# A change to a kernel

A Trainium2 kernel in raw Bass. Each change is traced through the code before it is run; then its result is given, and at the end why.

## The inputs

From the reference program:

~~~python
D_MODEL = 1024
BATCH = 1
SEQ = 256
DEPTH = 1
N_META = 16
LEAD = 128
N_PAD = LEAD - N_META
M_HEADS = 4
M_HEAD_DIM = D_MODEL // M_HEADS
M_INNER = M_HEADS * M_HEAD_DIM
CONV_W = 4
CHUNK = 64
F_BIAS_LO = 3.0
F_BIAS_HI = 6.0
A_HEADS = 8
A_HEAD_DIM = D_MODEL // (2 * A_HEADS)
A_VDIM = 2 * A_HEAD_DIM
A_INNER = A_HEADS * A_VDIM
Q_BLOCK = 128
N_EXPERTS = 16
N_GROUPS = 4
EXPERTS_PER_GROUP = N_EXPERTS // N_GROUPS
TOP_K = 2
D_EXPERT = D_MODEL
DN_ALPHA = (2 * DEPTH) ** 0.25
DN_BETA = (8 * DEPTH) ** -0.25
LN_EPS = 1e-5
NEG = -1e30
SPLITS = (M_INNER, M_INNER, M_HEADS, M_HEADS, A_INNER, A_INNER, A_INNER, D_MODEL, D_MODEL)
D_IN = 7176
kernel_name = 'hybrid_mlstm_diffattn_groupmoe_block'
~~~

The reference program's inputs, by name, type and shape:

~~~text
x: float32 [1, 256, 1024]
meta_tokens: float32 [16, 1024]
ln_in_g: float32 [1024]
ln_in_b: float32 [1024]
w_in: float32 [1, 1024, 7176]
conv_w: float32 [1, 4, 1024]
conv_b: float32 [1, 1024]
wq_m: float32 [1, 4, 256, 256]
wk_m: float32 [1, 4, 256, 256]
wv_m: float32 [1, 4, 256, 256]
b_i: float32 [1, 4]
b_f: float32 [1, 4]
m_norm_g: float32 [1, 1024]
lam_q1: float32 [1, 64]
lam_k1: float32 [1, 64]
lam_q2: float32 [1, 64]
lam_k2: float32 [1, 64]
a_norm_g: float32 [1, 128]
w_branch_m: float32 [1, 1024, 1024]
w_branch_a: float32 [1, 1024, 1024]
w_out: float32 [1, 1024, 1024]
ln1_g: float32 [1, 1024]
ln1_b: float32 [1, 1024]
ln2_g: float32 [1, 1024]
ln2_b: float32 [1, 1024]
w_router: float32 [1024, 16]
router_bias: float32 [16]
w_gate_e: float32 [1, 16, 1024, 1024]
w_up_e: float32 [1, 16, 1024, 1024]
w_down_e: float32 [1, 16, 1024, 1024]
~~~

## The kernel

This version passes the check below. Parts that the changes do not touch are left out, as marked.

~~~python
import math
from contextlib import ExitStack
import concourse.bass as bass
from concourse import mybir
F32 = mybir.dt.float32
F32R = mybir.dt.float32r
I32 = mybir.dt.int32
BF16 = mybir.dt.bfloat16
ALU = mybir.AluOpType
ACT = mybir.ActivationFunctionType
AX = mybir.AxisListType
P = 128
D = 1024
KB = D // P
META = 16
T = 256
S = META + T
TT = T // P
STILES = ((0, P), (P, P), (2 * P, META))
MH, MD = 4, 256
AH, AD, AV = 8, 64, 128
CONV = 4
NE, NG, EPG = 16, 4, 4
SLOTS = 64
MAXBLK = T // SLOTS
UNITS = NE + 2 * T // SLOTS + 2
D_IN = 7176
ALPHA = 2.0 ** 0.25
LAM_INIT = 0.8 - 0.6 * math.exp(-0.3 * 0)
EPS = 1e-5
BIG = 1e30
TINY = 1.2e-38
XM, OG, KA, QA, VA, GA, GB, WM, WA = range(9)
COLUMN = {XM: 0, OG: 1024, QA: 2056, KA: 3080, VA: 4104, GA: 5128, GB: 6152}
MATRICES = [XM, OG, "heads", KA, QA, VA, GA, GB, WM, WA, "out"]
PIECES = 2 * KB
NBUF = 4
OUT_BASE = PIECES * 9
FIRST_E = len(MATRICES)
LAP = [(FIRST_E + j) // 3 - ((FIRST_E + j) % 3 == MATRICES.index("heads") % 3) for j in range(3)]
ESLOT = [(FIRST_E + j) % 3 for j in range(3)]
def slot_of(section):
    return MATRICES.index(section) % 3
def lap_of(section):
    m, heads = MATRICES.index(section), MATRICES.index("heads")
    return m // 3 + 1 - (m > heads and m % 3 == heads % 3)
# ... lines 47 to 49 left out
    def __init__(self, eng, sem):
        self.eng, self.sem, self.n, self.base = eng, sem, 0, 0
    def __call__(self, ins):
        self.n += 1
        return ins.then_inc(self.sem, 1)
    def settle(self):
        self.eng.wait_ge(self.sem, self.base + self.n)
def build(ctx, nc, x, meta, ln_in_g, ln_in_b, w_in, conv_w, conv_b, wq, wk, wv, b_i, b_f, m_norm_g,
# ... lines 58 to 60 left out
    def bytes_of(shape, dt):
        n = 2 if dt == BF16 else 4
        for d in shape[1:]:
            n *= d
        return n
    def perm(name, shape, dt=F32):
        t = nc.alloc_sbuf_tensor_at(name, shape, dt, offset=top[0])
        top[0] += (bytes_of(shape, dt) + 31) // 32 * 32
        return t
# ... lines 70 to 72 left out
    wlo = perm("wlo", [P, NBUF, 4 * P], F32R)
    ident = perm("ident", [P, P])
    ident_b = perm("ident_b", [P, P], BF16)
    late_b = perm("late_b", [P, P], BF16)
    ahead_b = perm("ahead_b", [P, P], BF16)
    before_b = perm("before_b", [P, P], BF16)
    one = perm("one", [P, 1])
    one_b = perm("one_b", [P, 1], BF16)
    first = perm("first", [P, EPG, EPG])
    crow = perm("crow", [81, P])
    gain4 = perm("gain4", [P, 2, 4])
    bias4 = perm("bias4", [P, 2, 4])
    rout_b = perm("rout_b", [P, NE])
    nmr = perm("nmr", [P, TT])
    slotno = perm("slotno", [P, 2, SLOTS])
    sel_at = top[0]
    sel = perm("sel", [MH, MH, P])
    boff = perm("boff", [P, MAXBLK])
    minus_half = perm("minus_half", [P, 2 * AH])
    rank16 = perm("rank16", [P, NE])
    unitno = perm("unitno", [1, UNITS])
    chan = perm("chan", [P, 81])
    mrow = perm("mrow", [MH, S])
    at_col = perm("at_col", [P, 3, MH])
    em_col = perm("em_col", [P, TT, MH])
    gate_bias = perm("gate_bias", [MH, 2])
    wr = perm("wr", [P, KB, NE])
    rbias = perm("rbias", [P, NE])
    stats = perm("stats", [P, 3, 2, 6])
    mv = perm("mv", [P, 3, 2])
    ve = perm("ve", [P, 3])
    rstd = perm("rstd", [P, 3])
    stats8 = perm("stats8", [P, TT * MH, 6])
    mv8 = perm("mv8", [P, TT * MH, 2])
    ve8 = perm("ve8", [P, TT * MH])
    rstd8 = perm("rstd8", [P, TT * MH])
    den = perm("den", [P, MH, TT])
    rden = perm("rden", [P, MH, TT])
    neglam = perm("neglam", [P, 1])
# ... lines 112 to 117 left out
    AHEAD = 144 + S
    ahead_w = nc.alloc_sbuf_tensor_at("ahead_w", [P, AHEAD], BF16, offset=sel_at)
    work = (top[0] + 63) // 64 * 64
    def at(name, shape, offset, dt=F32):
        return nc.alloc_sbuf_tensor_at(name, shape, dt, offset=work + offset)
# ... lines 123 to 125 left out
    F = 25600
# ... lines 127 to 143 left out
    before = at("before", [P, P], F + 39072)
    SCAN = 2 * P
# ... lines 146 to 158 left out
    ea = at("ea", [P, 2, 2, 416], F + 47424)
    att = at("att", [P, 3 * P], F + 54080)
    junk = at("junk", [P, P], F + 36864)
    ym_hi = at("ym_hi", [P, KB, T], F, F32R)
    ym_lo = at("ym_lo", [P, KB, T], F + 8192, F32R)
    ya_hi = at("ya_hi", [P, KB, T], F + 36864, F32R)
    ya_lo = at("ya_lo", [P, KB, T], F + 45056, F32R)
    sg2 = at("sg2", [P, KB, T], F + 55616)
    merged = at("merged", [P, KB, T], F + 28672)
    mtmp = at("mtmp", [P, 2, T], F + 53248)
    mg_hi = at("mg_hi", [P, KB, T], 0, F32R)
    mg_lo = at("mg_lo", [P, KB, T], 8192, F32R)
    h1 = at("h1", [P, TT, D], F)
    acc = at("acc", [P, TT, D], F + 8192)
    ht = at("ht", [P, KB, T], F + 8192)
    mask_b = at("mask_b", [P, TT, NE], F + 20480, BF16)
    rout_sum = at("rout_sum", [P, 2, NE], F + 38400)
    wr_b = at("wr_b", [P, KB, NE], F + 54080)
    rt = at("rt", [P, 16, TT * NE], split_area - work)
    diag = at("diag", [32 + KB, D], F + 16384)
    xsb = at("xsb", [P, 512], 19456)
    gsig = at("gsig", [P, 512], split_area - work)
    gs = at("gs", [P, 512], split_area + 2048 - work)
    hs = at("hs", [P, 512], split_area + 4096 - work)
    hid = at("hid", [P, 4, 2, SLOTS], split_area + 6144 - work)
    mask = at("mask", [P, TT, NE], F + 20544)
    comb = at("comb", [P, TT, NE], F + 20672)
    slot = at("slot", [P, TT, NE], F + 20800)
    counts = at("counts", [1, NE], F + 20928)
    nblk_f = at("nblk_f", [1, NE], F + 20992)
    ends_f = at("ends_f", [1, 2, 32 + NE], F + 21056)
    blocks = at("blocks", [1, 3, NE], F + 21440, I32)
    unit_of = at("unit_of", [1, 2, UNITS], F + 21632, I32)
    total = at("total", [1, 1], F + 21856, I32)
    table_load = at("table_load", [1, 1], F + 21888)
    unit_f = at("unit_f", [1, 2, UNITS], F + 21920)
    passed = at("passed", [1, UNITS, NE], F + 16384)
    gate_x = at("gate_x", [P, KB, D], F + 31264)
    up_x_left = at("up_x_left", [P, 4, D], 0)
# ... lines 198 to 205 left out
    ps = nc.alloc_psum_tensor("ps", [P, 8, 512], F32)
    turned1 = ps[:, 0:4, :].rearrange("p a (b c) -> p (a b) c", c=T)
    s = Semaphores()
    s.x_in0 = nc.alloc_semaphore("x_in0")
    s.x_in1 = nc.alloc_semaphore("x_in1")
    s.x_in2 = nc.alloc_semaphore("x_in2")
    s.crow_in = nc.alloc_semaphore("crow_in")
    s.rows_in_in = nc.alloc_semaphore("rows_in_in")
    s.gb_in = nc.alloc_semaphore("gb_in")
    s.lam_in = nc.alloc_semaphore("lam_in")
    s.wif_in = nc.alloc_semaphore("wif_in")
    s.wr_in = nc.alloc_semaphore("wr_in")
    s.rb_in = nc.alloc_semaphore("rb_in")
    s.heads_in = nc.alloc_semaphore("heads_in")
    s.rows2_in = nc.alloc_semaphore("rows2_in")
    s.stored = nc.alloc_semaphore("stored")
    s.masks_ready = nc.alloc_semaphore("masks_ready")
    s.consts = nc.alloc_semaphore("consts")
    s.dve = nc.alloc_semaphore("dve")
    s.act = nc.alloc_semaphore("act")
    s.pool = nc.alloc_semaphore("pool")
    s.xn_ready = nc.alloc_semaphore("xn_ready")
    s.var_ready = nc.alloc_semaphore("var_ready")
    s.rstd_ready = nc.alloc_semaphore("rstd_ready")
    s.hres_scaled = nc.alloc_semaphore("hres_scaled")
    s.hres_ready = nc.alloc_semaphore("hres_ready")
    s.rows_t = nc.alloc_semaphore("rows_t")
    s.chan_ready = nc.alloc_semaphore("chan_ready")
    s.ht_t = nc.alloc_semaphore("ht_t")
    s.h_full = nc.alloc_semaphore("h_full")
    s.h_hi = nc.alloc_semaphore("h_hi")
    s.h_lo = nc.alloc_semaphore("h_lo")
    s.wif_split = nc.alloc_semaphore("wif_split")
    s.if_done = nc.alloc_semaphore("if_done")
    s.hi_ready = nc.alloc_semaphore("hi_ready")
    s.lo_ready = nc.alloc_semaphore("lo_ready")
    s.pieces_used = nc.alloc_semaphore("pieces_used")
    s.conv_acc = nc.alloc_semaphore("conv_acc")
    s.conv_sig = nc.alloc_semaphore("conv_sig")
    s.xc_ready = nc.alloc_semaphore("xc_ready")
    s.hp_done = nc.alloc_semaphore("hp_done")
    s.hp_act = nc.alloc_semaphore("hp_act")
    s.ot_t = nc.alloc_semaphore("ot_t")
    s.ot_ready = nc.alloc_semaphore("ot_ready")
    s.gates_ready = nc.alloc_semaphore("gates_ready")
    s.gates_t = nc.alloc_semaphore("gates_t")
    s.aux_ready = nc.alloc_semaphore("aux_ready")
    s.scan_e = nc.alloc_semaphore("scan_e")
    s.scan_l = nc.alloc_semaphore("scan_l")
    s.exp_ready = nc.alloc_semaphore("exp_ready")
    s.mb_done = nc.alloc_semaphore("mb_done")
    s.sc_done = nc.alloc_semaphore("sc_done")
    s.e_done = nc.alloc_semaphore("e_done")
    s.w_done = nc.alloc_semaphore("w_done")
    s.num_done = nc.alloc_semaphore("num_done")
    s.hh_done = nc.alloc_semaphore("hh_done")
    s.var8 = nc.alloc_semaphore("var8")
    s.rstd8_ready = nc.alloc_semaphore("rstd8_ready")
    s.hn_ready = nc.alloc_semaphore("hn_ready")
    s.vm_ones = nc.alloc_semaphore("vm_ones")
    s.sg_ready = nc.alloc_semaphore("sg_ready")
    s.va_t = nc.alloc_semaphore("va_t")
    s.va_ready = nc.alloc_semaphore("va_ready")
    s.lam_sum = nc.alloc_semaphore("lam_sum")
    s.lam_exp = nc.alloc_semaphore("lam_exp")
    s.s_done = nc.alloc_semaphore("s_done")
    s.nmax_done = nc.alloc_semaphore("nmax_done")
    s.exp_done = nc.alloc_semaphore("exp_done")
    s.attn_done = nc.alloc_semaphore("attn_done")
    s.tr_done = nc.alloc_semaphore("tr_done")
    s.at_act = nc.alloc_semaphore("at_act")
    s.at_dve = nc.alloc_semaphore("at_dve")
    s.av_done = nc.alloc_semaphore("av_done")
    s.o_copied = nc.alloc_semaphore("o_copied")
    s.o_squared = nc.alloc_semaphore("o_squared")
    s.vara = nc.alloc_semaphore("vara")
    s.rstda_ready = nc.alloc_semaphore("rstda_ready")
    s.ya_ready = nc.alloc_semaphore("ya_ready")
    s.ym_t = nc.alloc_semaphore("ym_t")
    s.ym_hi_s = nc.alloc_semaphore("ym_hi_s")
    s.ym_lo_s = nc.alloc_semaphore("ym_lo_s")
    s.ya_t = nc.alloc_semaphore("ya_t")
    s.ya_hi_s = nc.alloc_semaphore("ya_hi_s")
    s.ya_lo_s = nc.alloc_semaphore("ya_lo_s")
    s.ym_full = nc.alloc_semaphore("ym_full")
    s.ya_full = nc.alloc_semaphore("ya_full")
    s.merged_s = nc.alloc_semaphore("merged_s")
    s.mg_hi_s = nc.alloc_semaphore("mg_hi_s")
    s.mg_lo_s = nc.alloc_semaphore("mg_lo_s")
    s.resid_done = nc.alloc_semaphore("resid_done")
    s.var1 = nc.alloc_semaphore("var1")
    s.rstd1 = nc.alloc_semaphore("rstd1")
    s.h1_ready = nc.alloc_semaphore("h1_ready")
    s.ht_t1 = nc.alloc_semaphore("ht_t1")
    s.ht_ready = nc.alloc_semaphore("ht_ready")
    s.nmr_ready = nc.alloc_semaphore("nmr_ready")
    s.gain4_in = nc.alloc_semaphore("gain4_in")
    s.rout_in = nc.alloc_semaphore("rout_in")
    s.rout_done = nc.alloc_semaphore("rout_done")
    s.wr_ready = nc.alloc_semaphore("wr_ready")
    s.rows_b = nc.alloc_semaphore("rows_b")
    s.diag_zero = nc.alloc_semaphore("diag_zero")
    s.diag_in = nc.alloc_semaphore("diag_in")
    s.xg_scaled = nc.alloc_semaphore("xg_scaled")
    s.logit_done = nc.alloc_semaphore("logit_done")
    s.router_exp = nc.alloc_semaphore("router_exp")
    s.exp_r = nc.alloc_semaphore("exp_r")
    s.mask_ready = nc.alloc_semaphore("mask_ready")
    s.rank_done = nc.alloc_semaphore("rank_done")
    s.units_ready = nc.alloc_semaphore("units_ready")
    s.pick_ready = nc.alloc_semaphore("pick_ready")
    s.gath_done = nc.alloc_semaphore("gath_done")
    s.xg_ready = nc.alloc_semaphore("xg_ready")
    s.gate_used = nc.alloc_semaphore("gate_used")
    s.up_used = nc.alloc_semaphore("up_used")
    s.down_used = nc.alloc_semaphore("down_used")
    s.xsb_ready = nc.alloc_semaphore("xsb_ready")
    s.xt_done = nc.alloc_semaphore("xt_done")
    s.gsig_ready = nc.alloc_semaphore("gsig_ready")
    s.gs_ready = nc.alloc_semaphore("gs_ready")
    s.hs_ready = nc.alloc_semaphore("hs_ready")
    s.ht_done = nc.alloc_semaphore("ht_done")
    s.hid_ready = nc.alloc_semaphore("hid_ready")
    s.scat_done = nc.alloc_semaphore("scat_done")
    s.acc_added = nc.alloc_semaphore("acc_added")
    s.wpt_t = nc.alloc_semaphore("wpt_t")
    s.wpt_ready = nc.alloc_semaphore("wpt_ready")
    s.z_ready = nc.alloc_semaphore("z_ready")
    s.wpick_ready = nc.alloc_semaphore("wpick_ready")
    s.fin_var = nc.alloc_semaphore("fin_var")
    s.fin_rstd = nc.alloc_semaphore("fin_rstd")
    s.fin_ready = nc.alloc_semaphore("fin_ready")
    raw_in = [[nc.alloc_semaphore(f"raw_in_{a}_{q}") for q in range(4)] for a in range(3)]
    evac = [nc.alloc_semaphore(f"evac_{n}") for n in range(9)]
    gate_x_in = [nc.alloc_semaphore(f"gate_x_in_{half}") for half in range(2)]
    up_x_in = [nc.alloc_semaphore(f"up_x_in_{part}") for part in range(3)]
    VA_BANK = (4, 5, 6, 0, 1, 3)
    B_GATE, B_UP, B_Z, B_GATH, B_HT, B_XT, B_SCAT = 0, 1, 2, 3, 4, 5, (6, 7, 0, 3)
    block = ctx.enter_context(nc.Block())
    def four_rows(w, half):
        return w[512 * half:512 * half + 512, :].rearrange("(p j) c -> p j c", p=P)
    def raw_half(slot_no, half):
        return raw[:, slot_no, 4 * half:4 * half + 4, :]
    def flat(tile):
        return tile.rearrange("p j c -> p (j c)")
    def every_fourth(rows, a):
        return rows.rearrange("p (i b) -> p b i", b=4)[:, a, :]
    def raw_quarter(slot_no, q):
        return raw[:, slot_no, 2 * q:2 * q + 2, :]
    def rows_of(w, q):
        return w[256 * q:256 * q + 256, :].rearrange("(j p) c -> p j c", p=P)
    def piece(section, blk, kh):
        a = slot_of(section)
        return raw[:, a, 4 * kh:4 * kh + 4, bass.ds(blk * P, P)]
    def out_piece(n):
        half, k = divmod(n, KB)
        return raw[:, slot_of("out"), k, 512 * half:512 * half + 512]
    def bank(section, blk_odd):
        return 2 * (section % 2) + blk_odd
    def c_conv(w, blk):
        return chan[:, bass.ds(w * KB + blk, 1)]
    C_CONVB, C_LNG, C_LNB, C_MG, C_AG, C_L1G, C_L1B = 32, 40, 48, 56, 64, 65, 73
    @block.sync
    def _(sp):
# ... lines 370 to 376 left out
        for m, what in enumerate(MATRICES):
# ... lines 378 to 381 left out
            if what == KA:
                sp.dma_start(wr[:], w_router.rearrange("(k p) e -> p k e", p=P)).then_inc(s.wr_in, 16)
                sp.dma_start(rbias[:], router_bias.partition_broadcast(P)).then_inc(s.rb_in, 16)
            if what == "heads":
# ... lines 386 to 389 left out
            if what == "out":
                sp.wait_ge(s.diag_zero, 2)
                for r0, v in ((0, ln1_g), (32, ln1_b)):
                    for k in range(KB):
                        sp.dma_start(diag[r0 + k:r0 + k + 1, P * k:P * k + P], v[0:1, P * k:P * k + P]).then_inc(s.diag_in, 16)
            if what in free:
                kind, done = free[what]
# ... lines 397 to 426 left out
        def expert_rows(w, e, half):
            return w[0, bass.ds(e, 1), 512 * half:512 * half + 512, :].rearrange("e (p j) c -> p (e j) c", p=P)
        def last_block(e):
            return sp.value_load(blocks[0:1, 2, bass.ds(e, 1)], min_val=0, max_val=UNITS)
        def fetch_gate(e, odd):
            last = last_block(e - 2)
            for half in range(2):
                sp.wait_ge(s.gate_used, last * 4 + (2 * half + 2))
                if odd:
                    sp.dma_start(flat(gate_x[:, 4 * half:4 * half + 4, :]), flat(expert_rows(w_gate, e, half))
                                 ).then_inc(gate_x_in[half], 16)
                else:
                    sp.dma_start(flat(raw_half(ESLOT[0], half)), flat(expert_rows(w_gate, e, half))
                                 ).then_inc(raw_in[ESLOT[0]][half], 16)
# ... lines 441 to 453 left out
        def fetch_down(e):
            last = last_block(e - 1)
            for half in range(2):
                sp.wait_ge(s.down_used, last * 4 + (2 * half + 2))
                sp.dma_start(flat(raw_half(ESLOT[2], half)), flat(expert_rows(w_down, e, half))
                             ).then_inc(raw_in[ESLOT[2]][half], 16)
# ... lines 460 to 484 left out
    def _(pool):
        own = Steps(pool, s.pool)
        for t, v in ((ident, 0.0), (late, 0.0), (ahead, 0.0), (before, 1.0), (sel, 0.0), (one, 1.0), (one_b, 1.0), (first, 0.0),
                     (minus_half, -0.5)):
            own(pool.memset(t[:], v))
# ... lines 490 to 524 left out
                                   csig[:, j:j + 1, :], ALU.mult).then_inc(s.xc_ready, 1)
        pool.wait_ge(s.if_done, 1)
        pool.wait_ge(s.xc_ready, KB + 2)
        pool.memset(vm[:, :, :, MD:MD + 1], 1.0).then_inc(s.vm_ones, 1)
        pool.wait_ge(s.hp_done, 28)
        for b in range(2):
            pool.memset(wgt[:, b, 1, 0:112], 0.0).then_inc(s.vm_ones, 1)
            pool.wait_ge(s.vm_ones, 2 + 2 * b)
            pool.memset(wgt[0:META, b, 2, 0:240], 0.0).then_inc(s.vm_ones, 1)
            pool.wait_ge(s.vm_ones, 3 + 2 * b)
        pool.wait_ge(s.mb_done, MH)
        pool.wait_ge(s.masks_ready, 4)
        pool.memset(ahead_w[:], 0.0).then_inc(s.masks_ready, 1)
        pool.wait_ge(s.masks_ready, 5)
        pool.tensor_copy(ahead_w[:, META:META + P], ahead_b[:]).then_inc(s.masks_ready, 1)
        pool.tensor_copy(ahead_w[:, AHEAD - P:AHEAD], ahead_b[:]).then_inc(s.masks_ready, 1)
        pool.wait_ge(s.var8, 1)
        pool.tensor_tensor(rstd8[:], ve8[:], minus_half[:, 0:TT * MH], ALU.pow).then_inc(s.rstd8_ready, 1)
        pool.wait_ge(s.s_done, AH)
        pool.memset(diag[0:KB, :], 0.0).then_inc(s.diag_zero, 1)
        pool.memset(diag[32:32 + KB, :], 0.0).then_inc(s.diag_zero, 1)
        pool.wait_ge(s.diag_zero, 2)
        pool.wait_ge(s.vara, 1)
        pool.tensor_tensor(rstda[:], vea[:], minus_half[:], ALU.pow).then_inc(s.rstda_ready, 1)
        pool.wait_ge(s.var1, 1)
        pool.tensor_tensor(rstd[:, 0:TT], ve[:, 0:TT], minus_half[:, 0:TT], ALU.pow).then_inc(s.rstd1, 1)
        pool.wait_ge(s.resid_done, 2 * TT)
        pool.memset(zsb[:], 0.0).then_inc(s.z_ready, 1)
        pool.memset(wpt[:], 0.0).then_inc(s.wpt_ready, 1)
        for t in range(TT):
            pool.wait_ge(s.fin_var, t + 1)
            pool.tensor_tensor(rstd[:, t:t + 1], ve[:, t:t + 1], minus_half[:, t:t + 1], ALU.pow).then_inc(s.fin_rstd, 1)
    @block.scalar
    def _(act):
        for r0, v in ((0, conv_w[0].rearrange("w (b c) -> (w b) c", c=P)), (32, conv_b[0].rearrange("(b c) -> b c", c=P)),
                      (40, ln_in_g.rearrange("(b c) -> b c", c=P)), (48, ln_in_b.rearrange("(b c) -> b c", c=P)),
                      (56, m_norm_g[0].rearrange("(b c) -> b c", c=P)), (64, a_norm_g),
                      (65, ln1_g[0].rearrange("(b c) -> b c", c=P)), (73, ln1_b[0].rearrange("(b c) -> b c", c=P))):
            act.dma_start(crow[r0:r0 + v.shape[0], :], v).then_inc(s.crow_in, 16)
        with nc.allow_non_contiguous_dma(reason="a few short vectors"):
            for tile, v in ((gain4, ln1_g), (bias4, ln1_b)):
                act.dma_start(tile[:], v[0].rearrange("(c i a) -> i c a", c=2, a=4)).then_inc(s.gain4_in, 16)
# ... lines 567 to 574 left out
        def split(section, blk, odd):
            for kh in range(2):
                if section == XM:
                    act.wait_ge(raw_in[0][blk // 2], 16)
                elif isinstance(blk, int) and blk == 0:
                    for q in (2 * kh, 2 * kh + 1):
                        act.wait_ge(raw_in[slot_of(section)][q], 16 * lap_of(section))
                act.wait_ge(s.pieces_used, blk * 2 + (PIECES * section + kh + 1))
                b = 2 * odd + kh
                act.copy(whi[:, b, :].rearrange("p (k c) -> p k c", c=P), piece(section, blk, kh)).then_inc(s.hi_ready, 1)
        def evacuate(section, blk, odd):
# ... lines 586 to 590 left out
            if section == XM:
                act.copy(xm[:, b1, CONV - 1:], src[:, 0:S].unsqueeze(1)).then_inc(evac[XM], 1)
            elif section == OG:
                act.activation(ot[:, b1, :], src[:, 0:T].unsqueeze(1), ACT.Sigmoid).then_inc(evac[OG], 1)
            elif section == KA:
                act.copy(ka[:, b1, :], src[:, 0:S].unsqueeze(1)).then_inc(evac[KA], 1)
            elif section == QA:
                act.mul(qa[:, b1, :], src[:, 0:T].unsqueeze(1), AD ** -0.5).then_inc(evac[QA], 1)
            elif section == VA:
                act.copy(vat[:, b1, :], src[:, 0:S].unsqueeze(1)).then_inc(evac[VA], 1)
            elif section == GA:
                act.copy(sg[:, b1, :], src[:, 0:T].unsqueeze(1)).then_inc(evac[GA], 1)
            else:
                act.activation(sg2[:, b1, :], src[:, 0:T].unsqueeze(1), ACT.Sigmoid).then_inc(evac[GB], 1)
        def stream(section, following, extra=None):
            if section in (XM, OG, GB, WA):
# ... lines 607 to 630 left out
        def split_out(n):
            if n < KB and n % 2 == 0:
                act.wait_ge(raw_in[slot_of("out")][n // 2], 16 * lap_of("out"))
            act.wait_ge(s.pieces_used, OUT_BASE + n + 1)
            act.copy(whi[:, n % NBUF, :], out_piece(n)).then_inc(s.hi_ready, 1)
        def conv_sigmoid(behind, odd):
            blk = behind - 2
            if blk < 0:
                return
            act.wait_ge(s.conv_acc, blk + 1)
            act.wait_ge(s.xc_ready, blk + 1)
            act.activation(csig[:, odd, :], xc[:, bass.ds(blk, 1), :], ACT.Sigmoid).then_inc(s.conv_sig, 1)
# ... lines 643 to 688 left out
        def keep_values(g):
            st, half = g % 3, g // 3
            n = STILES[st][1]
            act.wait_ge(s.va_t, g + 1)
            act.copy(va[0:n, st, 512 * half:512 * half + 512], ps[0:n, VA_BANK[g], :]).then_inc(s.va_ready, 1)
        def left_values(blk, odd):
            if isinstance(blk, int) and blk == KB - 2:
                for g in range(3):
                    keep_values(g)
        stream(VA, GA, left_values)
        def softmax_exp(h):
            act.wait_ge(s.nmax_done, h + 1)
            if h >= 2:
                act.wait_ge(s.tr_done, h - 1)
                act.wait_ge(s.attn_done, h - 1)
            for t, (c0, n) in ((1, (144, S)), (0, (0, 144))):
                for half in range(2):
                    last = act.activation(ea[:, h % 2, half, c0:c0 + n], ps[:, 4 + 2 * (h % 2) + half, c0:c0 + n],
                                          ACT.Exp, bias=nmax[:, h % 2, t, half:half + 1],
                                          accum_out=rsum[:, h % 2, t, half:half + 1])
                last.then_inc(s.exp_done, 1)
        def squares(h):
            act.wait_ge(s.o_copied, h + 1)
            for t in range(TT):
                if h + t:
                    act.wait_ge(s.o_squared, TT * h + t)
                act.activation(junk[:], oall[:, t, P * h:P * h + P], ACT.Square,
                               accum_out=ssq[:, t * AH + h:t * AH + h + 1]).then_inc(s.o_squared, 1)
# ... lines 717 to 737 left out
        def branch_hi(full, hi_sem, hi):
            def step(blk, odd):
                act.wait_ge(full, blk + 1)
                act.copy(hi[:, bass.ds(blk, 1), :], mtmp[:, odd:odd + 1, :]).then_inc(hi_sem, 1)
            return step
        ym_step = branch_hi(s.ym_full, s.ym_hi_s, ym_hi)
        def gate_and_hi(blk, odd):
            ym_step(blk, odd)
            act.wait_ge(evac[GA], blk + 3)
            act.activation(sg[:, blk, :], sg[:, blk, :], ACT.Sigmoid).then_inc(s.sg_ready, 1)
        stream(GB, WM, gate_and_hi)
        stream(WM, WA, branch_hi(s.ya_full, s.ya_hi_s, ya_hi))
        def merged_hi(ahead, odd):
            blk = ahead - 1
            if blk >= 0:
                act.wait_ge(s.merged_s, blk + 3)
                act.copy(mg_hi[:, blk, :], merged[:, blk, :]).then_inc(s.mg_hi_s, 1)
# ... lines 755 to 758 left out
        for b in range(4):
            if b == 2:
                act.activation(table_load[:], neglam[0:1, :], ACT.Exp)
            act.wait_ge(s.ht_t1, b + 1)
            act.copy(ht[:, 2 * b:2 * b + 2, :], turned1[:, 2 * b:2 * b + 2, :]).then_inc(s.ht_ready, 1)
        act.wait_ge(s.router_exp, 1)
        for t in range(TT):
# ... lines 766 to 785 left out
    def _(dve):
# ... lines 787 to 805 left out
        def low_half(k):
            dve.wait_ge(s.h_hi, k + 1)
            dve.tensor_tensor(lo_h[:, k, :], hfull[:, k % 2, :], hi_h[:, k, :].bitcast(F32),
                              ALU.subtract).then_inc(s.h_lo, 1)
# ... lines 810 to 818 left out
        def split(section, blk, odd):
            for kh in range(2):
                b = 2 * odd + kh
                dve.wait_ge(s.hi_ready, blk * 2 + (PIECES * section + kh + 1))
                dve.tensor_tensor(wlo[:, b, :].rearrange("p (k c) -> p k c", c=P), piece(section, blk, kh),
                                  whi[:, b, :].bitcast(F32).rearrange("p (k c) -> p k c", c=P),
                                  ALU.subtract).then_inc(s.lo_ready, 1)
        def evacuate(section, blk, odd):
            if section not in (WM, WA):
                return
            dve.wait_ge(s.pieces_used, blk * 2 + (PIECES * section + 2 + NBUF))
            src = ps[:, bank(section, odd), 0:T].unsqueeze(1)
            b1 = bass.ds(blk, 1)
            if section == WM:
# ... lines 833 to 842 left out
            def close(blk, odd):
                if section == WA:
                    evacuate(section, blk, odd)
                if extra:
                    extra(blk, odd)
                if section != WA:
                    evacuate(section, blk, odd)
# ... lines 850 to 878 left out
        def split_out(n):
            dve.wait_ge(s.hi_ready, OUT_BASE + n + 1)
            dve.tensor_tensor(wlo[:, n % NBUF, :], out_piece(n), whi[:, n % NBUF, :].bitcast(F32),
                              ALU.subtract).then_inc(s.lo_ready, 1)
# ... lines 883 to 910 left out
        def residual(blk, odd):
            n = blk - 2
            if n not in range(2 * TT):
                return
            t, add = n % TT, n // TT
            dve.wait_ge(s.rows_in_in, 32)
            if add:
                dve.wait_ge(s.hres_scaled, t + 1)
                dve.tensor_tensor(hres[:, t, :], hres[:, t, :], rows_in[:, 1, :], ALU.add).then_inc(s.hres_ready, 1)
            else:
                dve.wait_ge(s.xn_ready, t + 2)
                dve.tensor_tensor(hres[:, t, :], xt[:, t + 1, :], rows_in[:, 0, :], ALU.mult).then_inc(s.hres_scaled, 1)
# ... lines 923 to 942 left out
        def prefix(src, dst, op):
            step = 1
            while step < S:
                own(dve.tensor_tensor(scan[:, dst, SCAN:], scan[:, src, SCAN:],
                                      scan[:, src, SCAN - step:SCAN - step + S], op))
                own.settle()
                src, dst, step = dst, src, 2 * step
            return src
# ... lines 951 to 968 left out
        def weights(h):
            dve.wait_ge(s.e_done, h + 1)
            dve.wait_ge(s.sc_done, h + 1)
            if h == 0:
                dve.wait_ge(s.vm_ones, 5)
            if h >= 2:
                dve.wait_ge(s.num_done, h - 1)
            b, e = 6 + h % 2, h % 2
            own(dve.tensor_tensor(wgt[:, e, 0, :], ps[:, b, 0:256], ex[:, e, 0:256], ALU.mult))
            own(dve.tensor_tensor(wgt[:, e, 1, 112:256], ps[:, b, 256:400], ex[:, e, 256:400], ALU.mult))
            dve.tensor_tensor(wgt[0:META, e, 2, 240:256], ps[0:META, b, 400:416], ex[0:META, e, 400:416],
                              ALU.mult).then_inc(s.w_done, 1)
# ... lines 981 to 1008 left out
        def head_stats(blk, odd):
            own(dve.bn_stats(stats8[:, bass.ds(blk, 1), :].rearrange("p a b -> p (a b)"),
                             hh8[:, bass.ds(blk, 1), :].rearrange("p a b -> p (a b)")))
        def head_norm(blk, odd):
            h1_ = hh8[:, bass.ds(blk, 1), :].rearrange("p a b -> p (a b)")
            dve.tensor_scalar(h1_, h1_, mv8[:, bass.ds(blk, 1), 0], rstd8[:, bass.ds(blk, 1)],
                              ALU.subtract, ALU.mult).then_inc(s.hn_ready, 1)
        stream(KA, QA, head_stats, per=1)
        own.settle()
        l1g = chan[:, C_L1G:C_L1G + KB].unsqueeze(2).to_broadcast([P, KB, NE])
        l1b = chan[:, C_L1B:C_L1B + KB].unsqueeze(2).to_broadcast([P, KB, NE])
        dve.wait_ge(s.wr_in, 16)
        own(dve.tensor_tensor(wr_b[:], wr[:], l1b, ALU.mult))
        own.settle()
        own(dve.tensor_tensor(wr[:], wr[:], l1g, ALU.mult))
        own(dve.tensor_reduce(rout_sum[:, 1, :], wr_b[:].rearrange("p k e -> p e k"), AX.X, ALU.add))
        own.settle()
        dve.tensor_reduce(rout_sum[:, 0, :], wr[:].rearrange("p k e -> p e k"), AX.X, ALU.add).then_inc(s.rout_in, 1)
        for i in range(TT * MH):
            own(dve.bn_aggr(mv8[:, i, :], stats8[:, i, :]))
# ... lines 1029 to 1032 left out
        dve.wait_ge(s.rout_done, 1)
        dve.scalar_tensor_tensor(out=wr[:], in0=ps[:, 7, 0:NE].unsqueeze(1).to_broadcast([P, KB, NE]), scalar=-1.0 / D,
                                 in1=wr[:], op0=ALU.mult, op1=ALU.add).then_inc(s.wr_ready, 1)
        dve.tensor_copy(rout_b[:], ps[:, 7, NE:2 * NE]).then_inc(s.wr_ready, 1)
        stream(VA, GA)
        def row_max(h):
            dve.wait_ge(s.s_done, h + 1)
            b = 4 + 2 * (h % 2)
            for t, (c0, n) in enumerate(((0, 144), (144, S))):
                last = dve.tensor_reduce(nmax[:, h % 2, t, :], ps[:, b:b + 2, c0:c0 + n], AX.X, ALU.max, negate=True)
            last.then_inc(s.nmax_done, 1)
# ... lines 1044 to 1059 left out
        def take_output(h):
            dve.wait_ge(s.av_done, h + 1)
            for t in range(TT):
                ins = dve.tensor_scalar(oall[:, t, P * h:P * h + P], ps[:, 1, 2 * P + P * t:3 * P + P * t],
                                        rinv[:, h % 2, t, 0:1], None, ALU.mult)
                if t:
                    ins.then_inc(s.o_copied, 1)
                else:
                    own(ins)
# ... lines 1069 to 1085 left out
        def output_norm(n0, n):
            some = slice(n0, n0 + n)
            dve.wait_ge(s.rstda_ready, 1)
            dve.tensor_tensor(o4[:, some, :], o4[:, some, :], rstda[:, some].unsqueeze(2).to_broadcast([P, n, AV]),
                              ALU.mult).then_inc(s.ya_ready, 1)
        def branch(full, hi_sem, lo_sem, hi, lo, gain):
            def scale(blk, odd):
                dve.wait_ge(lo_sem, blk + 1)
                dve.tensor_scalar(mtmp[:, odd:odd + 1, :], turned[:, bass.ds(blk, 1), :], gain(blk), None,
                                  ALU.mult).then_inc(full, 1)
            def low(blk, odd):
                dve.wait_ge(hi_sem, blk + 1)
                b1 = bass.ds(blk, 1)
                dve.tensor_tensor(lo[:, b1, :], mtmp[:, odd:odd + 1, :], hi[:, b1, :].bitcast(F32),
                                  ALU.subtract).then_inc(lo_sem, 1)
            dve.sem_inc(lo_sem, 2)
            return scale, low
# ... lines 1103 to 1106 left out
        def norm_and_low(blk, odd):
            if blk == 0:
                dve.wait_ge(s.o_squared, TT * AH)
                dve.tensor_scalar(vea[:], ssq[:], 1.0 / AV, EPS, ALU.mult, ALU.add).then_inc(s.vara, 1)
                dve.wait_ge(s.o_copied, AH)
            else:
                output_norm(0 if blk == 1 else 2 * blk, 4 if blk == 1 else 2)
            low(blk, odd)
# ... lines 1115 to 1118 left out
        def merged_lo(ahead, odd):
            blk = ahead - 1
            if blk >= 0:
                dve.wait_ge(s.mg_hi_s, blk + 1)
                dve.tensor_tensor(mg_lo[:, blk, :], merged[:, blk, :], mg_hi[:, blk, :].bitcast(F32),
                                  ALU.subtract).then_inc(s.mg_lo_s, 1)
# ... lines 1125 to 1128 left out
        def residual_half(t, c):
            dve.scalar_tensor_tensor(out=h1[:, t, 512 * c:512 * c + 512], in0=hres[:, t, 512 * c:512 * c + 512],
                                     scalar=ALPHA, in1=ps[:, 4 + 2 * t + c, :], op0=ALU.mult,
                                     op1=ALU.add).then_inc(s.resid_done, 1)
        def stats_half(t, c):
            dve.wait_ge(s.resid_done, TT * c + t + 1)
            own(dve.bn_stats(stats[:, t, c, :], h1[:, t, 512 * c:512 * c + 512]))
# ... lines 1136 to 1155 left out
        def variance(t, buf, summed, ready):
            for c in range(2):
                dve.wait_ge(*summed(c))
                own(dve.bn_stats(stats[:, t, c, :], buf[:, t, 512 * c:512 * c + 512]))
            own.settle()
            own(dve.bn_aggr(mv[:, t, :], stats[:, t, :, :]))
            own.settle()
            dve.tensor_scalar(ve[:, t:t + 1], mv[:, t, 1:2], EPS, None, ALU.add).then_inc(ready, 1)
        def val(r):
            return rt[:, r, :].rearrange("p (t e) -> p t e", e=NE)
        def grp(r):
            return rt[:, r, :].rearrange("p (t g i) -> p t g i", g=NG, i=EPG)
        def load_unit(u):
            return (dve.value_load(unit_of[0:1, 0, bass.ds(u, 1)], min_val=0, max_val=NE - 1),
                    dve.value_load(unit_of[0:1, 1, bass.ds(u, 1)], min_val=0, max_val=MAXBLK - 1))
        def pick_tokens(e, b):
            for t in range(TT):
                dve.tensor_scalar(pick[:, t, :], slotno[:].rearrange("p a b -> p (a b)"), boff[:, bass.ds(b, 1)],
                                  slot[:, t, bass.ds(e, 1)], ALU.add, ALU.is_equal).then_inc(s.pick_ready, 1)
        def weigh(e):
            for t in range(TT):
                dve.tensor_scalar(wpick[:, t, :], pick[:, t, :], comb[:, t, bass.ds(e, 1)], None,
                                  ALU.mult).then_inc(s.wpick_ready, 1)
        def by_slot(v):
            return v[:].rearrange("p c a -> p a c").unsqueeze(3).to_broadcast([P, 4, 2, SLOTS])
        def take_gathered(n):
            dve.tensor_tensor(xg[:], ps[:, B_XT, :].rearrange("p (a c s) -> p a c s", c=2, s=SLOTS), by_slot(gain4),
                              ALU.mult).then_inc(s.xg_scaled, 1)
            dve.wait_ge(s.xg_scaled, n)
            dve.tensor_tensor(xg[:], xg[:], by_slot(bias4), ALU.add).then_inc(s.xg_ready, 1)
# ... lines 1186 to 1202 left out
        TG = TT * NG
# ... lines 1204 to 1211 left out
        own(dve.tensor_reduce(best, sel8, AX.X, ALU.max))
        own(dve.tensor_tensor(pair8, sel8.unsqueeze(2).to_broadcast([P, TG, EPG, EPG]),
                              sel8.unsqueeze(3).to_broadcast([P, TG, EPG, EPG]), ALU.subtract))
        own.settle()
        own(dve.tensor_tensor(gpair2, best2.unsqueeze(2).to_broadcast([P, TT, NG, NG]),
                              best2.unsqueeze(3).to_broadcast([P, TT, NG, NG]), ALU.subtract))
        own(dve.tensor_tensor(pairs.rearrange("p (b q) -> p b q", b=TG), pairs.rearrange("p (b q) -> p b q", b=TG),
                              wins.unsqueeze(1).to_broadcast([P, TG, EPG * EPG]), ALU.is_ge))
        own.settle()
        own(dve.tensor_tensor(gpair.rearrange("p (t q) -> p t q", t=TT), gpair.rearrange("p (t q) -> p t q", t=TT),
                              wins.unsqueeze(1).to_broadcast([P, TT, NG * NG]), ALU.is_ge))
        own(dve.tensor_reduce(rt[:, 10, :], pairs.rearrange("p (n j) -> p n j", j=EPG), AX.X, ALU.add))
        own.settle()
        own(dve.tensor_reduce(rt[:, 11, 0:TG], gpair.rearrange("p (n j) -> p n j", j=NG), AX.X, ALU.add))
        own.settle()
        own(dve.scalar_tensor_tensor(out=rt[:, 12, :].rearrange("p (b i) -> p b i", i=EPG),
                                     in0=rt[:, 11, 0:TG].unsqueeze(2).to_broadcast([P, TG, EPG]), scalar=float(NE),
                                     in1=rt[:, 10, :].rearrange("p (b i) -> p b i", i=EPG), op0=ALU.mult, op1=ALU.add))
        own.settle()
# ... lines 1231 to 1244 left out
        own.settle()
        own(dve.tensor_tensor(comb[:], val(9), rt[:, 15, 28:28 + TT].unsqueeze(2).to_broadcast([P, TT, NE]), ALU.mult))
        own(dve.tensor_scalar(nblk_f[:], counts[:], float(SLOTS), 1.0, ALU.is_gt, ALU.add))
        own.settle()
# ... lines 1249 to 1270 left out
        weigh(0)
        every = unitno[:].unsqueeze(2).to_broadcast([1, UNITS, NE])
        own(dve.tensor_tensor(passed[:], every, ends_f[:, src, 32:].unsqueeze(1).to_broadcast([1, UNITS, NE]), ALU.is_ge))
        own.settle()
        own(dve.tensor_reduce(unit_f[:, 0, :], passed[:], AX.X, ALU.add))
        own.settle()
        own(dve.tensor_tensor(passed[:], passed[:], nblk_f[:].unsqueeze(1).to_broadcast([1, UNITS, NE]), ALU.mult))
        own.settle()
        own(dve.tensor_reduce(unit_f[:, 1, :], passed[:], AX.X, ALU.add))
# ... lines 1280 to 1341 left out
    def _(pe):
        mm = pe.matmul
        pe.sem_inc(s.pieces_used, NBUF)
        def keep_warm(bank_no, n):
            for _ in range(n):
                mm(ps[:, bank_no, 0:P], ident[:], ident[:], start=True, stop=True)
# ... lines 1348 to 1351 left out
        for k in range(KB):
# ... lines 1353 to 1357 left out
            pe.transpose(ps[:, k % 4, META + P:S], xt[:, 2, c], ident[:]).then_inc(s.ht_t, 1)
        keep_warm(7, 16)
        pe.wait_ge(s.h_lo, KB)
        def width(section, c0):
            return S - c0 if section not in (WM, WA) else T
        def products(o, b, hi, lo, c0, n, kh):
            for kk in range(4):
                k = 4 * kh + kk
                w1, w2 = whi[:, b, P * kk:P * kk + P], wlo[:, b, P * kk:P * kk + P]
                mm(o, w1, hi[:, k, c0:c0 + n], start=(k == 0), stop=False)
                mm(o, w1, lo[:, k, c0:c0 + n], start=False, stop=False)
                last = mm(o, w2, hi[:, k, c0:c0 + n], start=False, stop=(k == KB - 1))
            last.then_inc(s.pieces_used, 1)
        def stream(section, hi, lo, c0, before_sem, blocks=KB):
            n = width(section, c0)
            if before_sem is not None:
                pe.wait_ge(*before_sem)
            pe.sem_inc(evac[section], 2)
            with pe.Fori(0, blocks // 2) as i:
                for j in range(2):
                    o = ps[:, bank(section, j), 0:n]
                    pe.wait_ge(evac[section], i * 2 + (j + 1))
                    for kh in range(2):
                        pe.wait_ge(s.lo_ready, i * 4 + (PIECES * section + 2 * j + kh + 1))
                        products(o, 2 * j + kh, hi, lo, c0, n, kh)
        def stream_piece(section, hi, lo, c0, blk, kh):
            n = width(section, c0)
            if kh == 0:
                pe.wait_ge(evac[section], blk + 1)
            pe.wait_ge(s.lo_ready, PIECES * section + 2 * blk + kh + 1)
            products(ps[:, bank(section, blk % 2), 0:n], 2 * (blk % 2) + kh, hi, lo, c0, n, kh)
# ... lines 1389 to 1473 left out
        pe.wait_ge(s.rout_in, 1)
        mm(ps[:, 7, 0:2 * NE], one[:].to_broadcast([P, P]), rout_sum[:].rearrange("p a e -> p (a e)"), start=True,
           stop=True).then_inc(s.rout_done, 1)
        stream(VA, hi_h, lo_h, 0, (evac[KA], KB + 2), KB - 2)
        def turn_values(g):
            st, half = g % 3, g // 3
            s0, n = STILES[st]
            for k in range(4):
                last = pe.transpose(ps[0:n, VA_BANK[g], P * k:P * k + P], vat[:, 4 * half + k, s0:s0 + n], ident[:])
            last.then_inc(s.va_t, 1)
        def attend(h):
            if h >= 2:
                pe.wait_ge(s.exp_done, 2 * (h - 1))
            b = 4 + 2 * (h % 2)
            for half in range(2):
                mm(ps[:, b + half, 0:AHEAD], ident_b[:], ahead_w[:], start=True, stop=False, skip_group_check=True)
            for t, (c0, n) in enumerate(((0, 144), (144, S))):
                for half in range(2):
                    r = slice(AD * half, AD * half + AD)
                    last = mm(ps[:, b + half, c0:c0 + n], qa[r, h, P * t:P * t + P], ka[r, h, 0:n], start=False,
                              stop=True, skip_group_check=True)
            last.then_inc(s.s_done, 1)
# ... lines 1496 to 1515 left out
        def turn(src, turned, ks=range(KB)):
            for k in ks:
                for t in range(TT):
                    c = T * (k % 2) + P * t
                    last = pe.transpose(ps[:, 4 + k // 2, c:c + P], src[:, t, P * k:P * k + P], ident[:])
            last.then_inc(turned, 1)
# ... lines 1522 to 1556 left out
        stream(GB, hi_h, lo_h, META, (s.o_copied, AH))
        pe.wait_ge(s.ym_full, KB)
        pe.wait_ge(s.ya_ready, KB - 1)
        turn(oall, s.ya_t)
        pe.wait_ge(s.ym_lo_s, KB + 2)
        stream(WM, ym_hi, ym_lo, 0, (evac[GA], KB + 2))
        pe.wait_ge(s.ya_lo_s, KB + 2)
        stream(WA, ya_hi, ya_lo, 0, (evac[GB], KB + 2))
        def turn_half(half):
            for t in range(TT):
                pe.wait_ge(s.resid_done, TT * half + t + 1)
                for k in range(4 * half, 4 * half + 4):
                    last = pe.transpose(turned1[:, k, P * t:P * t + P], h1[:, t, P * k:P * k + P], ident[:])
                    if t == TT - 1 and k % 2:
                        last.then_inc(s.ht_t1, 1)
        def logits(half):
            for k in range(4 * half, 4 * half + 4):
                pe.wait_ge(s.ht_ready, max(k // 2 + 1, 2))
                for t in range(TT):
                    last = mm(ps[:, t, 0:NE], ht[:, k, P * t:P * t + P], wr[:, k, :], start=(k == 0), stop=(k == KB - 1))
            return last
        for n in range(PIECES):
            half, k = divmod(n, KB)
            if half == 0:
                pe.wait_ge(s.mg_lo_s, k + 1)
            pe.wait_ge(s.lo_ready, OUT_BASE + n + 1)
            for t in range(TT):
                o = ps[:, 4 + 2 * t + half, :]
                c = slice(P * t, P * t + P)
                mm(o, mg_hi[:, k, c], whi[:, n % NBUF, :], start=(k == 0), stop=False)
                mm(o, mg_lo[:, k, c], whi[:, n % NBUF, :], start=False, stop=False)
                last = mm(o, mg_hi[:, k, c], wlo[:, n % NBUF, :], start=False, stop=(k == KB - 1))
            last.then_inc(s.pieces_used, 1)
            if n == PIECES - 2:
                pe.wait_ge(evac[WM], KB + 2)
                pe.wait_ge(evac[WA], KB + 2)
                turn_half(0)
        logits(0)
        turn_half(1)
        logits(1).then_inc(s.logit_done, 1)
        pe.wait_ge(s.diag_in, 16 * 2 * KB)
        for c in range(2):
            for r0, b in ((0, (6, 7)), (32, (2, 4))):
                last = mm(ps[:, b[c], :], one[r0:r0 + KB, :].to_broadcast([KB, P]), diag[r0:r0 + KB, 512 * c:512 * c + 512],
                          start=True, stop=True)
        last.then_inc(s.rows_b, 1)
        pe.wait_ge(s.mask_ready, 1)
        g = dict(skip_group_check=True)
        ones_b = one_b[:].to_broadcast([P, P])
        mm(ps[:, 5, 0:2 * NE], before_b[:], mask_b[:].rearrange("p t e -> p (t e)"), start=True, stop=False, **g)
        mm(ps[:, 5, NE:2 * NE], ones_b, mask_b[:, 0, :], start=False, stop=True, **g)
        mm(ps[:, 5, 2 * NE:3 * NE], ones_b, mask_b[:, 0, :], start=True, stop=False, **g)
        mm(ps[:, 5, 2 * NE:3 * NE], ones_b, mask_b[:, 1, :], start=False, stop=True, **g).then_inc(s.rank_done, 1)
        pe.sem_inc(s.acc_added, 4)
        def scatter():
            for j in range(4):
                t, c = divmod(j, 2)
                r0 = SLOTS * c
                mm(ps[:, B_SCAT[j], :], wpt[r0:r0 + SLOTS, t, :], zsb[r0:r0 + SLOTS, :], start=True,
                   stop=True).then_inc(s.scat_done, 1)
        def gather():
            for t in range(TT):
                for c in range(2):
                    r0 = SLOTS * c
                    last = mm(ps[r0:r0 + SLOTS, B_GATH, :], pick[:, t, 0:SLOTS], h1[:, t, 512 * c:512 * c + 512],
                              start=(t == 0), stop=(t == TT - 1))
            last.then_inc(s.gath_done, 1)
        def turn_rows(bank_no, rows, turned):
            for a in range(4):
                last = pe.transpose(ps[:, bank_no, P * a:P * a + P], every_fourth(rows, a), ident[:])
            last.then_inc(turned, 1)
        pe.wait_ge(s.pick_ready, TT)
        pe.wait_ge(s.h1_ready, TT)
        gather()
        pe.wait_ge(s.xsb_ready, 1)
        turn_rows(B_XT, xsb[:], s.xt_done)
        pe.wait_ge(s.units_ready, 1)
        def unit(u, e, odd):
            def product(j, lhs, bank_no, used):
                for q in range(4):
                    half = q // 2
                    w = raw[:, ESLOT[j], 2 * q:2 * q + 2, :]
                    if j == 0 and odd:
                        w = gate_x[:, 2 * q:2 * q + 2, :]
                        pe.wait_ge(gate_x_in[half], e * 8 + 8)
                    elif j == 1 and odd:
                        w = up_x_right[q - 2] if half else up_x_left[:, 2 * q:2 * q + 2, :]
                        pe.wait_ge(up_x_in[q - 1 if half else 0], e * 8 + 8)
                    elif j < 2:
                        pe.wait_ge(raw_in[ESLOT[j]][half], e * 8 + 16 * (LAP[j] + 1))
                    else:
                        pe.wait_ge(raw_in[ESLOT[j]][half], e * 16 + 16 * (LAP[j] + 1))
                    for k in (2 * q, 2 * q + 1):
                        for c in range(2):
                            r0 = SLOTS * c
                            last = mm(ps[r0:r0 + SLOTS, bank_no, :], lhs[:, k % 4, k // 4, :],
                                      w[:, k % 2, 512 * c:512 * c + 512], start=(k == 0), stop=(k == KB - 1))
                    last.then_inc(used, 1)
# ... lines 1655 to 1686 left out
_INS = ['x', 'meta_tokens', 'ln_in_g', 'ln_in_b', 'w_in', 'conv_w', 'conv_b', 'wq_m', 'wk_m', 'wv_m', 'b_i', 'b_f',
        'm_norm_g', 'lam_q1', 'lam_k1', 'lam_q2', 'lam_k2', 'a_norm_g', 'w_branch_m', 'w_branch_a', 'w_out',
        'ln1_g', 'ln1_b', 'ln2_g', 'ln2_b', 'w_router', 'router_bias', 'w_gate_e', 'w_up_e', 'w_down_e']
_OUTS = [((1, T, D), 'float32')]
def kernel(**inputs):
# ... lines 1692 to 1696 left out
    for name in _INS:
        a = _np.ascontiguousarray(inputs[name])
        arrays[f"in_{name}_dram"] = a
        args.append(nc.dram_tensor(f"in_{name}_dram", a.shape, mybir.dt.from_np(a.dtype), kind="ExternalInput").ap())
    for i, (shape, dtype) in enumerate(_OUTS):
        dt = mybir.dt.from_np(_np.dtype(dtype))
        args.append(nc.dram_tensor(f"out_{i}_dram", shape, dt, kind="ExternalOutput").ap())
# ... lines 1704 to 1708 left out
~~~

## The check

Each version is built for the chip and then run in the instruction-level simulator with its race detector on. The run must end, and the outputs must be finite and agree with the reference within bounds. A version can fail by a data race, a semaphore race, a deadlock, NaN or inf, wrong values, a read of memory that it has not written, or a refusal by the build. The simulator fills memory that was never written with NaN and refuses most reads of bytes that still belong to an earlier tile.

## Change 1, to the kernel above

~~~diff
--- before.py
+++ after.py
@@ -89,6 +89,7 @@
     sel = perm("sel", [MH, MH, P])
     boff = perm("boff", [P, MAXBLK])
     minus_half = perm("minus_half", [P, 2 * AH])
+    row_sel = perm("row_sel", [P, 2])
     rank16 = perm("rank16", [P, NE])
     unitno = perm("unitno", [1, UNITS])
     chan = perm("chan", [P, 81])
@@ -175,7 +176,7 @@
     rout_sum = at("rout_sum", [P, 2, NE], F + 38400)
     wr_b = at("wr_b", [P, KB, NE], F + 54080)
     rt = at("rt", [P, 16, TT * NE], split_area - work)
-    diag = at("diag", [32 + KB, D], F + 16384)
+    diag = at("diag", [P, D], F + 16384)
     xsb = at("xsb", [P, 512], 19456)
     gsig = at("gsig", [P, 512], split_area - work)
     gs = at("gs", [P, 512], split_area + 2048 - work)
@@ -541,9 +542,12 @@
         pool.wait_ge(s.var8, 1)
         pool.tensor_tensor(rstd8[:], ve8[:], minus_half[:, 0:TT * MH], ALU.pow).then_inc(s.rstd8_ready, 1)
         pool.wait_ge(s.s_done, AH)
-        pool.memset(diag[0:KB, :], 0.0).then_inc(s.diag_zero, 1)
-        pool.memset(diag[32:32 + KB, :], 0.0).then_inc(s.diag_zero, 1)
+        pool.memset(diag[:], 0.0).then_inc(s.diag_zero, 1)
+        pool.memset(row_sel[:], 0.0).then_inc(s.diag_zero, 1)
         pool.wait_ge(s.diag_zero, 2)
+        pool.memset(row_sel[0:KB, 0:1], 1.0).then_inc(s.diag_zero, 1)
+        pool.memset(row_sel[32:32 + KB, 1:2], 1.0).then_inc(s.diag_zero, 1)
+        pool.wait_ge(s.diag_zero, 4)
         pool.wait_ge(s.vara, 1)
         pool.tensor_tensor(rstda[:], vea[:], minus_half[:], ALU.pow).then_inc(s.rstda_ready, 1)
         pool.wait_ge(s.var1, 1)
@@ -1573,7 +1577,8 @@
             for k in range(4 * half, 4 * half + 4):
                 pe.wait_ge(s.ht_ready, max(k // 2 + 1, 2))
                 for t in range(TT):
-                    last = mm(ps[:, t, 0:NE], ht[:, k, P * t:P * t + P], wr[:, k, :], start=(k == 0), stop=(k == KB - 1))
+                    last = mm(ps[:, t, 0:P].rearrange("p (r e) -> p r e", e=NE), ht[:, k, P * t:P * t + P],
+                              wr[:, k, :].unsqueeze(1).to_broadcast([P, P // NE, NE]), start=(k == 0), stop=(k == KB - 1))
             return last
         for n in range(PIECES):
             half, k = divmod(n, KB)
@@ -1593,13 +1598,16 @@
                 turn_half(0)
         logits(0)
         turn_half(1)
+        keep_warm(4, 2)
         logits(1).then_inc(s.logit_done, 1)
         pe.wait_ge(s.diag_in, 16 * 2 * KB)
-        for c in range(2):
-            for r0, b in ((0, (6, 7)), (32, (2, 4))):
-                last = mm(ps[:, b[c], :], one[r0:r0 + KB, :].to_broadcast([KB, P]), diag[r0:r0 + KB, 512 * c:512 * c + 512],
+        pe.wait_ge(s.diag_zero, 4)
+        for r, b in ((0, (6, 7)), (1, (2, 4))):
+            for c in range(2):
+                last = mm(ps[:, b[c], :], row_sel[:, r:r + 1].to_broadcast([P, P]), diag[:, 512 * c:512 * c + 512],
                           start=True, stop=True)
         last.then_inc(s.rows_b, 1)
+        keep_warm(5, 4)
         pe.wait_ge(s.mask_ready, 1)
         g = dict(skip_group_check=True)
         ones_b = one_b[:].to_broadcast([P, P])
@@ -1625,6 +1633,7 @@
             for a in range(4):
                 last = pe.transpose(ps[:, bank_no, P * a:P * a + P], every_fourth(rows, a), ident[:])
             last.then_inc(turned, 1)
+        keep_warm(1, 3)
         pe.wait_ge(s.pick_ready, TT)
         pe.wait_ge(s.h1_ready, TT)
         gather()
~~~

### Trace

1. The hunks in order.
 - `row_sel = perm("row_sel", [P, 2])`: 8 bytes, 32 after padding, placed after `minus_half`. Every later permanent tile and possibly `work` move up.
 - `diag` grows from 40 to 128 partitions at the same bytes, F+16384 to F+20480.
 - Pool: one `memset` of all of `diag`, one of `row_sel`, a wait, then two memsets of ones. `diag_zero` now ends at 4.
 - `logits`: output 128 columns of banks 0 and 1 instead of 16, moving operand `wr[:, k, :]` broadcast 8 times.
 - `keep_warm(4, 2)` between `turn_half(1)` and `logits(1)`.
 - The row broadcast contracts 128 partitions against `row_sel`, waits for `diag_zero` 4, and has its loops swapped.
 - `keep_warm(5, 4)` after `rows_b`; `keep_warm(1, 3)` before the `pick_ready` wait.

2. Space. Does the extra tile overflow SBUF? `raw` is indexed as 3 slots of 8 by 1024 fp32, 98304 bytes. `whi` and `wlo` take 8192 each. The printed tiles from `ident` to `neglam` add up to about 8000, so the old permanent area is about 122688 bytes plus lines 112 to 117. The highest printed end that can be formed is `gate_x`: 25600 + 31264 + 32768 = 89632 above `work`. That makes 212320 plus the hidden tiles. The Trainium skill's SBUF page gives about 208 KiB usable, so only a few hundred bytes remain for the hidden tiles and the growth. The growth is 32 bytes, and `work` rounds up to 64, so it moves by 0 or 64. Six hidden lines holding small tiles such as `nmax`, `ssq` and `vea` would leave room, but they are left out, and so is `split_area`. This stays a small residual risk.

3. Does the shift break the overlay `ahead_w` at `sel_at`? `ahead_w` has 416 bf16 values, 832 bytes, and `sel` reserves 4*128*4 = 2048. `row_sel` comes after `boff` and `minus_half`, beyond `sel`'s end, so `ahead_w` cannot reach it.

4. Does the larger `diag` overwrite live data on partitions 8..31 and 40..127? Printed neighbours: `ym_lo` ends at F+8192+8192 = F+16384; `acc` and `ht` end at F+16384 too; `mask_b` begins at F+20480. `passed` shares partition 0 and is written late. Lines 127 to 143 and 146 to 158 hide other tenants. The old memsets already cleared all 4096 bytes on partitions 0..7 and 32..39 at the same point, and those bytes then had to survive until `rows_b`. A tile that starts at partition 0 and is live then would already have met those rows. The remaining case is a tenant whose last reader of the upper partitions finishes later.

5. That case is attention, where `r = slice(AD * half, ...)` reads partitions 64..127 in a separate matmul. The order in `attend` is half 0 then half 1, with `last.then_inc(s.s_done, 1)` on the half 1 matmul of t = 1. Matmuls complete in program order, as the Trainium skill's TensorE page states, so `pool.wait_ge(s.s_done, AH)` covers both halves of head 7.

6. `diag_zero`. Pool's first two memsets bring it to 2 and Pool waits for 2 before issuing the other two. SP's `wait_ge(s.diag_zero, 2)` therefore means that `diag` and `row_sel` are both zeroed; increments 3 and 4 cannot stand in. The DMAs into `diag` follow the zeroing. The ones go to `row_sel[0:8, 0]` and `row_sel[32:40, 1]` after the full memset has completed, which also covers the GPSIMD core ordering warning. PE waits for 4, the sum of all increments. Pool's own wait for 4 depends on its own memsets only, so no cycle forms.

7. Values of the broadcast. For r = 0, output column j of bank 6 is the sum over 128 partitions of `row_sel[p, 0] * diag[p, j]`. Partition k = j // 128 holds `ln1_g[j]`; partitions 0..7 are otherwise zero; partitions 32..39 meet a zero weight and finite data. All 128 partitions of both operands are written, so no NaN enters. r = 1 takes rows 32..39 into banks 2 and 4. The old mapping was gain to (6, 7) and bias to (2, 4), so only the issue order differs. A stationary operand broadcast with step 0 is the form of `one[:].to_broadcast([P, P])`, and K = 128 is within the array.

8. `logits`. `ps[:, t, 0:P]` rearranged is [128, 8, 16], contiguous; the moving AP is [128, 8, 16] with a zero step, 128 columns. Both are plain element steps after dim 0, and the output stays in one bank. Columns 0..15 receive the same products as before.

9. Do the extra columns hit transposed data not yet copied? `turned1` places k = 0..3 in banks 0 and 1. The first trip, k = 0, waits for `ht_ready` max(1, 2) = 2, and ACT's copies b = 0 and 1 read exactly banks 0 and 1. Middle trip k = 4 waits for 3; last trip k = 7 waits for 4. `turn_half(1)` writes only banks 2 and 3. The start at k = 0 clears the bits of bank t, and k = 1..7 accumulate on all 128 columns. Nothing between writes banks 0 or 1.

10. `keep_warm(4, 2)` overwrites columns 0..127 of bank 4, which held the projection for t = 0, half 0. Could `residual_half(0, 0)` still be reading it? `turn_half(1)` waits for `resid_done` 2+0+1 = 3 and 2+1+1 = 4. There are four increments, one per `residual_half`, so 4 means all four reads of banks 4..7 are complete. PE reaches `keep_warm` after that wait. The open groups of `logits` are in banks 0 and 1, so its start clears none of their bits. The bias row later restarts bank 4.

11. `keep_warm(5, 4)`: bank 5 was t = 0, half 1, covered by the same `resid_done` 4. The next writer is the rank matmul with `start=True`, in order on PE. The `rows_b` readers use banks 6, 7, 2 and 4, so they do not meet bank 5. No `start` there removes a result.

12. `keep_warm(1, 3)` is the sharpest one: bank 1 holds the t = 1 logits, previously left alone until the `B_UP` products. PE has passed `mask_ready` 1 by then. The mask is chosen from both tiles' scores, so the instruction that takes the logits out of PSUM precedes it. Could ACT's exponentials read bank 1 beyond that point? ACT waits for `router_exp`, which DVE raises, and the loop body is in left-out lines 766 to 785. If the group selection uses the exponentiated scores, they finish first. The printed lines show no later reader of bank 1 before the `up` products; a late read is not visible.

13. `keep_warm` reads `ident`, a permanent tile still used by `turn_rows`, and increments nothing, so no semaphore count changes.

14. Weighing. No printed line gives a fault. The riskiest new access is `keep_warm(1, 3)` over the logits, closed by `pe.wait_ge(s.mask_ready, 1)` as far as the printed lines go. Next come the full-width `diag` memset, closed by `s_done` AH, and the small space growth. The forecast is that the version passes.

Verdict before the run: it passes the check (chance of passing: 84 in 100).

### Result

The version passed the check.

## Why change 1 passed

A near version failed with a data race:

~~~text
RaceCondition: Serialization hazard (Pool instruction with Q7 core 0 writing SBUF partitions 32-47 then Pool instruction with Q7 core 2 writing SBUF partitions 32-47): the earlier instruction is Pool instruction #50 and engine Pool is only synchronized with Pool instructions through #48 when the current instruction issues; two Q7 cores both reading, or both writing, the same 16 SBUF partitions at the same time can corrupt data and hang the Pool engine (seen on trn2 hardware). Make the Pool engine wait for the earlier instruction's completion before it issues the current one.
Earlier instruction:
[cut]
~~~

From that version to this one:

~~~diff
--- before.py
+++ after.py
@@ -308,5 +308,4 @@
     s.diag_zero = nc.alloc_semaphore("diag_zero")
     s.diag_in = nc.alloc_semaphore("diag_in")
-    s.sel_ready = nc.alloc_semaphore("sel_ready")
     s.xg_scaled = nc.alloc_semaphore("xg_scaled")
     s.logit_done = nc.alloc_semaphore("logit_done")
@@ -547,6 +546,7 @@
         pool.memset(row_sel[:], 0.0).then_inc(s.diag_zero, 1)
         pool.wait_ge(s.diag_zero, 2)
-        pool.memset(row_sel[0:KB, 0:1], 1.0).then_inc(s.sel_ready, 1)
-        pool.memset(row_sel[32:32 + KB, 1:2], 1.0).then_inc(s.sel_ready, 1)
+        pool.memset(row_sel[0:KB, 0:1], 1.0).then_inc(s.diag_zero, 1)
+        pool.memset(row_sel[32:32 + KB, 1:2], 1.0).then_inc(s.diag_zero, 1)
+        pool.wait_ge(s.diag_zero, 4)
         pool.wait_ge(s.vara, 1)
         pool.tensor_tensor(rstda[:], vea[:], minus_half[:], ALU.pow).then_inc(s.rstda_ready, 1)
@@ -1602,5 +1602,5 @@
         logits(1).then_inc(s.logit_done, 1)
         pe.wait_ge(s.diag_in, 16 * 2 * KB)
-        pe.wait_ge(s.sel_ready, 2)
+        pe.wait_ge(s.diag_zero, 4)
         for r, b in ((0, (6, 7)), (1, (2, 4))):
             for c in range(2):
~~~

The riskiest place is the pair of partial-width Pool memsets. `row_sel[32:32 + KB, 1:2]` starts at partition 32, so Q7 core 0 writes there. The next Pool compute instruction, `pool.tensor_tensor(rstda[:], vea[:], ...)`, is full width, so core 2 writes partitions 32-47. The deciding rule comes from the message: two Q7 cores must not both read, or both write, the same 16 partitions without a completion wait. It concerns partitions, so the different tiles do not help. The Trainium skill's GPSIMD page adds that consecutive Pool instructions are no barrier between cores.

Here `pool.wait_ge(s.diag_zero, 4)` follows the two memsets, which raise `diag_zero` from 2 to 4, so both have completed before `rstda` issues. In the near version they raised `sel_ready`, and Pool did not wait on it before `pool.wait_ge(s.vara, 1)`. The message fits: synchronized through #48 (likely the full `row_sel` memset, covered by the wait for 2), earlier instruction #50 (likely the partition-32 memset), later instruction likely the `rstda` power.

The first hazard direction, full-width zeroing before the partition-32 write, is held by `pool.wait_ge(s.diag_zero, 2)` in both versions. The warm-up matmuls, wide `diag` and broader `logits` caused no failure in the run.

On a chip. No chip run of this version is shown, and a pass in the simulator leaves that open.

The trace in hindsight. No step reached the deciding hazard: step 6 came nearest, treating the wait for 4 only as a possible cycle. Step 6 is too broad where it says the wait after zeroing "also covers the GPSIMD core ordering warning": the wait for 2 orders only zeroing before ones. The near version has that wait and fails; the wait for 4 orders the ones before the `rstda` power. The byte sums of step 2 recount correctly. Steps 2, 4 and 12 rested partly on left-out lines or a guess; the pass settles, for the simulator, the doubts about space, `diag` tenants and a late read of bank 1.

To carry over. When a Pool instruction on an operand starting at a nonzero partition is added beside full-width ones, map cores from each operand's start partition and check for a completion wait both before it and before the next Pool instruction, even where the tiles differ.
